# A change to a kernel

A Trainium2 kernel in raw Bass. Each change is traced through the code before it is run; then its result is given, and at the end why.

## The inputs

From the reference program:

~~~python
D_MODEL = 1024
BATCH = 1
SEQ = 512
DEPTH = 1
HEAD_DIM = 64
HEADS_PER_GROUP = 4
DILATION_GROUPS = ((128, 1), (512, 4), (2048, 16))
N_GROUPS = len(DILATION_GROUPS)
N_ATTN_HEADS = N_GROUPS * HEADS_PER_GROUP
ATTN_WIDTH = N_ATTN_HEADS * HEAD_DIM
ATTN_OUT_WIDTH = HEADS_PER_GROUP * HEAD_DIM
QUERY_BLOCK = 128
CONV_WIDTH = D_MODEL // 2
CONV_KERNEL = 31
N_BRANCHES = 2
SPLIT_POINTS = (ATTN_WIDTH, 2 * ATTN_WIDTH, 3 * ATTN_WIDTH, 3 * ATTN_WIDTH + 2 * CONV_WIDTH)
IN_COLS = 3 * ATTN_WIDTH + 2 * CONV_WIDTH + N_BRANCHES * D_MODEL
N_BUCKETS = 32
MAX_DISTANCE = 2048
N_EXPERTS = 16
N_EXPERT_GROUPS = 4
EXPERTS_PER_GROUP = N_EXPERTS // N_EXPERT_GROUPS
TOP_K = 2
D_FF_EXPERT = D_MODEL
MOE_BLOCK = 128
ALPHA = (2 * DEPTH) ** 0.25
BETA = (8 * DEPTH) ** -0.25
LN_EPS = 1e-5
kernel_name = "hybrid_dilated_attn_conformer_grouped_moe_deepnorm"
_drawn_inputs = setup_inputs
def setup_inputs(seed: int = 0) -> dict:
    key = jax.random.key(seed)
    ks = jax.random.split(key, 18)
    f32 = jnp.float32
    def nrm(k, shape, fan_in, scale=1.0):
        return jax.random.normal(k, shape, f32) * (scale * fan_in ** -0.5)
    def gain(k, shape):
        return 1.0 + 0.02 * jax.random.normal(k, shape, f32)
    def small(k, shape):
        return 0.02 * jax.random.normal(k, shape, f32)
    x = jax.random.normal(ks[0], (BATCH, SEQ, D_MODEL), f32)
    w_in = nrm(ks[1], (DEPTH, D_MODEL, IN_COLS), D_MODEL)
    w_in = w_in.at[..., 2 * ATTN_WIDTH:3 * ATTN_WIDTH].multiply(BETA)
    return {
        "x": x,
        "w_in": w_in,
        "w_attn_out": nrm(ks[2], (DEPTH, ATTN_OUT_WIDTH, D_MODEL), ATTN_OUT_WIDTH),
        "w_conv_out": nrm(ks[3], (DEPTH, CONV_WIDTH, D_MODEL), CONV_WIDTH),
        "w_o": nrm(ks[4], (DEPTH, D_MODEL, D_MODEL), D_MODEL, BETA),
        "conv_w": nrm(ks[5], (DEPTH, CONV_KERNEL, CONV_WIDTH), CONV_KERNEL),
        "conv_b": small(ks[6], (DEPTH, CONV_WIDTH)),
        "conv_ln_g": gain(ks[7], (DEPTH, CONV_WIDTH)),
        "conv_ln_b": small(ks[8], (DEPTH, CONV_WIDTH)),
        "ln_mix_g": gain(ks[9], (DEPTH, D_MODEL)),
        "ln_mix_b": small(ks[10], (DEPTH, D_MODEL)),
        "expert_w_gate_up": nrm(ks[11], (DEPTH, N_EXPERTS, D_MODEL, 2 * D_FF_EXPERT), D_MODEL, BETA),
        "expert_w_down": nrm(ks[12], (DEPTH, N_EXPERTS, D_FF_EXPERT, D_MODEL), D_FF_EXPERT, BETA),
        "ln_ffn_g": gain(ks[13], (DEPTH, D_MODEL)),
        "ln_ffn_b": small(ks[14], (DEPTH, D_MODEL)),
        "router_w": nrm(ks[15], (D_MODEL, N_EXPERTS), D_MODEL),
        "rel_bias": 0.5 * jax.random.normal(ks[16], (N_BUCKETS, N_ATTN_HEADS), f32),
    }
def setup_inputs(seed=0):
    import zlib
    import numpy as np
    out = dict(_drawn_inputs(seed))
    spreads = {}
    factors = {'conv_b': 6.404,
     'conv_ln_g': 25.363,
     'conv_ln_b': 64.631,
     'ln_ffn_g': 20.876,
     'ln_ffn_b': 21.752,
     'rel_bias': 20.761,
     'ln_mix_b': 2.702,
     'w_attn_out': 3.86}
    for name, (base, spread) in spreads.items():
        noise = np.random.default_rng([zlib.crc32(name.encode()), seed]).standard_normal(out[name].shape)
        drawn = base * np.exp(spread * noise) if base else spread * noise
        out[name] = __import__('jax').numpy.asarray(drawn.astype(out[name].dtype))
    for name, factor in factors.items():
        out[name] = (out[name] * factor).astype(out[name].dtype)
    return out
~~~

## The kernel

This version passes the check below. Parts that the changes do not touch are left out, as marked.

~~~python
from contextlib import ExitStack
import math
import numpy as np
import concourse.bass as bass
from concourse import mybir
F32 = mybir.dt.float32
F32R = mybir.dt.float32r
I32 = mybir.dt.int32
ALU = mybir.AluOpType
ACT = mybir.ActivationFunctionType
AX = mybir.AxisListType
P = 128
D = 1024
S = 512
NT = S // P
KT = D // P
HD = 64
# ... lines 18 to 20 left out
GW = HPG * HD
# ... lines 22 to 27 left out
NE = 16
# ... lines 29 to 34 left out
CH = 2048
CC = CH // KT
RM, HM = 3, 2
RE = 16
GU, DN = 8, 4
TAB = 32
MAXOV = TAB - 1 - NE
HALF = P // 2
STRIP = 32
STACK = 32 + HPG
FRONT = KT // 2
SHARE = (2, 3, 1, 1, 1, 4, 2, 6, 1, 3, 3, 3, 3, 3, 2, 2)
WIDE = 7
BY_PLACE = (0, 1, WIDE, 5, 9, 10, 11, 12, 13, 6, 14, 15, 2, 3, 4, 8)
FIXED = NE - 1
SECOND = TAB - 1
SKIP = 8 * S
STEPS = [(i, half) for i in range(FIXED) for half in ((None,) if SHARE[i] <= 3 else (0, 1))]
EXTRA = len(STEPS) - FIXED
# ... lines 54 to 60 left out
    i, half = STEPS[j]
# ... lines 62 to 66 left out
def downs(half):
    return DN if half is None else DN // 2
def chunk_places():
    gate, down, at = [], [], 0
    for j, (i, half) in enumerate(STEPS):
# ... lines 72 to 77 left out
GATE_AT, DOWN_AT, STATIC = chunk_places()
SPLIT = {GATE_AT[j] + c for j, (_, half) in enumerate(STEPS) if half is not None for c in range(gates(half))}
LATE = STATIC - 12 * FIXED
# ... lines 81 to 83 left out
    for half in range(2):
# ... lines 85 to 94 left out
NM = len(CHUNKS)
# ... lines 96 to 120 left out
    plan, at = {}, 0
# ... lines 122 to 133 left out
def build(nc, x, w_in, w_attn_out, w_conv_out, w_o, conv_w, conv_b, conv_ln_g, conv_ln_b,
# ... lines 135 to 137 left out
    with ctx:
        base = (nc.sbuf_base + 63) // 64 * 64
        KB = 1024
        def at(name, shape, dt, kb):
            return nc.alloc_sbuf_tensor_at(name, shape, dt, offset=base + int(kb * KB)).ap()
        def sem(name):
            return ctx.enter_context(nc.semaphore(name))
# ... lines 145 to 151 left out
        x1 = at("x1", [P, NT, D], F32, 88)
# ... lines 153 to 162 left out
        xt = at("xt", [P, NT, D], F32, 144)
# ... lines 164 to 171 left out
        lnm = at("lnm", [P, 2, D], F32, 116)
        csil = at("csil", [P, 2, S], F32, 128)
        RAW_KB = (184.5, 160, 168.5, 176.5, 152, 40, 48, 32, 56, 72, 64, 80, 0, 8, 16, 24)
        raw_e = [at(f"raw_e{s}", [P, CH], F32, RAW_KB[s]) for s in range(RE)]
        xe = [at(f"xe{s}", [P, D], F32, (104, 108)[s]) for s in range(2)]
        xe2 = at("xe2", [HALF, D], F32, 112)
        ye2 = at("ye2", [HALF, D], F32, 112)
        ye = [at(f"ye{s}", [P, D], F32, (116, 120)[s]) for s in range(2)]
        pe_sel = at("pe_sel", [P, 2, NT, P], F32, 128)
        wide = at("wide", [P, TAB, NE], F32, 132)
# ... lines 182 to 188 stand in the diff
        lnf = at("lnf", [P, 2, D], F32, RAW_KB[6])
        small = [194.5]
        def tiny(name, shape, dt=F32):
            n = int(np.prod(shape[1:])) * 4
            t = at(name, shape, dt, small[0])
            small[0] += (n + 31) // 32 * 32 / KB
            return t
        ident = tiny("ident", [P, P])
# ... lines 197 to 202 left out
        cst = tiny("cst", [P, 112])
# ... lines 204 to 207 left out
        stats = tiny("stats", [P, NT, 2, 6])
        mv = tiny("mv", [P, NT, 2])
# ... lines 210 to 224 left out
        gwt = tiny("gwt", [P, 2, NT])
# ... lines 226 to 231 left out
        warm = tiny("warm", [P, 1])
# ... lines 233 to 236 left out
        rows = tiny("rows", [P, NT, 2, 2], I32)
# ... lines 238 to 251 left out
        ps = ctx.enter_context(nc.psum_tensor("ps", [P, 8, S], F32)).ap()
# ... lines 253 to 257 left out
        raw_in_m = [sem(f"raw_in_m{s}") for s in range(RM)]
        SHARED = {5: 1, 6: 2, 7: 0}
        raw_in = [raw_in_m[SHARED[s]] if s in SHARED else sem(f"raw_in{s}") for s in range(RE)]
        M_USES = [len(range(SHARED[s], NM, RM)) if s in SHARED else 0 for s in range(RE)]
        front_in, front_hi, front_lo = sem("front_in"), sem("front_hi"), sem("front_lo")
        hi_ready, lo_ready = sem("hi_ready"), sem("lo_ready")
        chunk_used = sem("chunk_used")
        token_in = [sem(f"token_in{t}") for t in range(NT)]
        sq_in, tab_in, cw_in, ln_in, small_in = (sem(n) for n in
                                                       ("sq_in", "tab_in", "cw_in", "ln_in", "small_in"))
        cleared = sem("cleared")
        cw_T, cw_ready = sem("cw_T"), sem("cw_ready")
        xT_done, xh_ready, xl_ready = sem("xT_done"), sem("xh_ready"), sem("xl_ready")
        gt_mm, gt_sb, grow_out, gt_out, bm_in = (sem(n) for n in ("gt_mm", "gt_sb", "grow_out", "gt_out", "bm_in"))
        mix_split = sem("mix_split")
        proj_done, proj_evac, pair_used = sem("proj_done"), sem("proj_evac"), sem("pair_used")
        glu_sig, glu_done = sem("glu_sig"), sem("glu_done")
        conv_op = sem("conv_op")
        att_s, s_add, s_max, att_exp, r_den, att_p = (sem(n) for n in
                                                      ("att_s", "s_add", "s_max", "att_exp", "r_den", "att_p"))
        att_t, pt_evac, att_o, o_evac = sem("att_t"), sem("pt_evac"), sem("att_o"), sem("o_evac")
        ln_den, lse_ready, lse_T, mixv, mix_exp, mix_F, mixc, aT_sum, aT_hi, aT_ready = (
            sem(n) for n in ("ln_den", "lse_ready", "lse_T", "mixv", "mix_exp", "mix_F", "mixc", "aT_sum", "aT_hi",
                             "aT_ready"))
        cT_done, cstat, cnorm, cb_T, c_silu, c_hi, c_ready = (
            sem(n) for n in ("cT_done", "cstat", "cnorm", "cb_T", "c_silu", "c_hi", "c_ready"))
        sig1, sig0 = sem("sig1"), sem("sig0")
        mcv, mga, merged_sum, m_hi, m_ready = (sem(n) for n in ("mcv", "mga", "merged_sum", "m_hi", "m_ready"))
        xr_in, wo_done, wo_used, lnv, x1_ready = (
            sem(n) for n in ("xr_in", "wo_done", "wo_used", "lnv", "x1_ready"))
        x1_T, x1T_sb, logits, rv, r_exp, sel_ready, rank_mm, tables = (
            sem(n) for n in ("x1_T", "x1T_sb", "logits", "rv", "r_exp", "sel_ready", "rank_mm", "tables"))
        newton, residual = sem("newton"), sem("residual")
# ... lines 291 to 297 stand in the diff
        xe_late, second, xe_T, xt_ready = (sem(n) for n in ("xe_late", "second", "xe_T", "xt_ready"))
        silu_done, he_ready, he_T, hT_ready = (sem(n) for n in ("silu_done", "he_ready", "he_T", "hT_ready"))
        yc_ready, ye_ready, y_late, ye_free = (sem(n) for n in ("yc_ready", "ye_ready", "y_late", "ye_free"))
        y_out = [sem(f"y_out{s}") for s in range(2)]
# ... lines 302 to 309 stand in the diff
        wao_v = w_attn_out.rearrange("a (k p) c -> p (a k) c", p=P)
        wo_v = w_o.rearrange("a (k p) c -> p (a k) c", p=P)
        wgu_v = expert_w_gate_up.rearrange("a e (k p) c -> (a e) k p c", p=P)
        wgh_v = expert_w_gate_up.rearrange("a e (j k p) (t h c) -> (a e) h j p k t c", p=P, k=2, t=2, h=2)
        wdn_v = expert_w_down.rearrange("a e (c k p) n -> (a e) c p k n", p=P, k=2)
        x_v = x.rearrange("b (t p) d -> p (b t) d", p=P)
        out_v = out.rearrange("b (t p) d -> (b t) p d", p=P)
# ... lines 317 to 331 left out
            k = {"in": KT, "vpair": 4, "conv": CT, "attn": 2, "o": 2}[kind]
            return tile.rearrange("p (k c) -> p k c", k=k)
        def rows_of(i):
            n = slots_of(i)
            flat = xt_strip[i % 2] if isinstance(i, int) else xt_strip[1]
            return flat[:, 0:KT * n].rearrange("p (k c) -> p k c", c=n)
# ... lines 338 to 343 stand in the diff
        @block.sync
        def _(sp):
            def fetch(slot, src):
                dst = raw_e[slot]
                if len(src.shape) == 3:
                    dst = dst.rearrange("p (k c) -> p k c", k=2)
                sp.dma_start(dst, src).then_inc(raw_in[slot], 16)
            def fetch_half(slot, src):
                dst = raw_e[slot].rearrange("p (k t c) -> p k t c", k=2, t=2)
                for k in range(2):
                    sp.dma_start(dst[:, k], src[:, k]).then_inc(raw_in[slot], 16)
            def gate_source(e, half, c):
                if isinstance(e, int):
                    return wgu_v[e, c] if half is None else wgh_v[e, half, c]
                if half is None:
                    return wgu_v[bass.ds(e, 1)].rearrange("a c p n -> (a c) p n")[c]
                return wgh_v[bass.ds(e, 1)].rearrange("a h j p k t c -> (a h) j p k t c")[half][c]
            def down_source(e, c):
                return wdn_v[e, c] if isinstance(e, int) else wdn_v[bass.ds(e, 1)].rearrange(
                    "a c p k n -> (a c) p k n")[c]
            def load(p, src):
                sp.wait_ge(chunk_used, p - RE + 1)
                if p in SPLIT:
                    fetch_half(p % RE, src)
                else:
                    fetch(p % RE, src)
            def load_late(p, slot, src):
                sp.wait_ge(chunk_used, p - 11)
                fetch(slot, src)
            sp.dma_start(ident, c_square[0]).then_inc(sq_in, 16)
            for t in range(NT):
                sp.dma_start(xt[:, t], x_v[:, t]).then_inc(token_in[t], 16)
            for n in range(NM):
# ... lines 377 to 388 left out
                dst, src = in_tiles(raw_m[n % RM], n), mixer_source(n)
                if n == 0:
                    sp.dma_start(dst[:, 0:FRONT], src[:, 0:FRONT]).then_inc(front_in, 16)
                    dst, src = dst[:, FRONT:], src[:, FRONT:]
                sp.dma_start(dst, src).then_inc(raw_in_m[n % RM], 16)
# ... lines 394 to 409 left out
            for j in range(2, len(STEPS)):
# ... lines 411 to 415 left out
                before, part = STEPS[j - 1]
                for c in range(downs(part)):
                    load(DOWN_AT[j - 1] + c, down_source(ids[before], DN // 2 * (part or 0) + c))
            nblk = sp.value_load(eti[0:1, TAB:TAB + 1], min_val=0, max_val=MAXOV) + NE
# ... lines 420 to 446 left out
        def _(pool):
# ... lines 448 to 471 left out
            pool.dma_start(cst, c_square[3, :, 0:112]).then_inc(small_in, 16)
# ... lines 473 to 476 left out
            pool.dma_start(x1, x_v).then_inc(xr_in, 16)
            for j, v in enumerate((ln_mix_g, ln_mix_b)):
                pool.dma_start(lnm[:, j], bass.AP(v.tensor, 0, [[0, P], [1, D]])).then_inc(ln_in, 16)
# ... lines 480 to 484 left out
            for t in range(NT):
                pool.wait_ge(ln1_scaled, t + 1)
                pool.dma_start(x1n_v[t], x1[:, t]).then_inc(x1n_out, 16)
# ... lines 488 to 500 left out
            def scatter(i):
                n = min(slots_of(i), P)
                pool.wait_ge(ye_ready, i + 1)
# ... lines 504 to 520 left out
            for i in range(1, FIXED - 1):
                gather(i + 2)
                scatter(i - 1)
            scatter(FIXED - 2)
            pool.wait_ge(tables, 1)
            nblk = pool.value_load(eti[0:1, TAB:TAB + 1], min_val=0, max_val=MAXOV) + NE
            pool.wait_ge(y_out[0], FIXED // 2 * 16)
            pool.sem_inc(ye_free, 1)
            def store_last(i, copies):
                pool.tensor_copy(sidx[0:HALF], slots[0:HALF, bass.ds(2 * i + 1, 1)]).then_inc(pidx, 1)
                pool.wait_ge(ye_ready, i + 1)
                pool.sem_inc(steps_begun, 1)
                pool.wait_ge(pidx, copies)
                pool.sem_inc(steps_begun, 1)
                store_rows(sidx[0:HALF], ye[0][0:HALF], y_late)
                pool.wait_ge(y_late, (i - FIXED + 2) * 16)
                pool.sem_inc(ye_free, 1)
            with pool.Fori(FIXED, nblk) as i:
                pool.wait_ge(xe_T, i)
                pool.sem_inc(steps_begun, 1)
                pool.tensor_copy(gidx[0:HALF], slots[0:HALF, bass.ds(2 * i + 2, 1)]).then_inc(pidx, 1)
                pool.wait_ge(pidx, (i - FIXED) * 2 + 1)
                pool.sem_inc(steps_begun, 1)
                fetch_rows(xe[1][0:HALF], gidx[0:HALF], x1n, xe_late)
# ... lines 545 to 559 stand in the diff
                pe.matmul(dst, a1, b1, start=first, stop=False)
                pe.matmul(dst, a2, b2, start=False, stop=False)
            def with_lo(dst, a, b, last):
                return pe.matmul(dst, a, b, start=False, stop=last)
            pe.wait_ge(pool_set, 1)
            for _ in range(9):
                pe.matmul(ps[:, 7, 0:P], ones, ones, start=True, stop=True)
            pe.wait_ge(sq_in, 16)
            for t in range(NT):
                pe.wait_ge(token_in[t], 16)
                for k in range(KT):
                    mm = pe.transpose(ps[:, k, t * P:(t + 1) * P], xt[:, t, k * P:(k + 1) * P], ident)
# ... lines 572 to 574 left out
            for _ in range(8):
                pe.transpose(ps[:, 0, 0:P], xt[:, 0, 0:P], ident)
# ... lines 577 to 641 left out
            for s in range(58):
# ... lines 643 to 696 left out
                n, first, last = chunk_of_step(s)
# ... lines 698 to 725 left out
                if s in (12, 13):
                    g, half = 0, s - 12
                    for q in range(2):
                        i = 2 * half + q
                        dst = ps[:, bank, q * GW:(q + 1) * GW]
# ... lines 731 to 787 left out
            for place, (c, t) in enumerate(order):
# ... lines 789 to 802 left out
                for half in range(2):
                    if c == 0:
                        pe.wait_ge(mga, 2 * t + half + 1)
                    col = slice(half * 512, (half + 1) * 512)
                    for k in range(2):
                        kk = 2 * c + k
# ... lines 809 to 811 left out
                    for k in range(2):
                        kk = 2 * c + k
# ... lines 814 to 830 left out
            for t in range(NT - 1):
                rest = NT - 1 - t
                mm = pe.matmul(ps[:, 1, (t + 1) * NE:NT * NE].rearrange("p (t e) -> p t e", e=NE), ones,
                               sel[:, t].unsqueeze(1).to_broadcast([P, rest, NE]), start=False, stop=(rest == 1),
                               skip_group_check=True)
# ... lines 836 to 856 left out
            def transpose_rows(i, done):
                n = min(slots_of(i), P)
                if not (isinstance(done, int) and done == 0):
                    pe.wait_ge(hT_ready, done)
                if isinstance(i, int):
                    pe.wait_ge(xe_in[i % 2], (i + 1) // 2 * 16)
                else:
                    pe.wait_ge(xe_late, (i - FIXED) * 16)
                    pe.sem_inc(steps_begun, 1)
                src = xe[i % 2] if isinstance(i, int) else xe[1]
                for k in range(KT):
                    mm = pe.transpose(ps[:, 6 + k // 4, k % 4 * n:(k % 4 + 1) * n], src[0:n, k * P:(k + 1) * P],
                                      ident[0:n, 0:n])
                if isinstance(i, int) and i == WIDE:
                    pe.wait_ge(second, 16)
                    for k in range(KT):
                        mm = pe.transpose(ps[:, 5, k * HALF:(k + 1) * HALF], xe2[:, k * P:(k + 1) * P],
                                          ident[0:HALF, 0:HALF])
                mm.then_inc(xe_T, 1)
            def gate_chunk(i, c, w, xt, bank):
                for g in range(strips_of(i)):
                    for s in range(4):
                        at_ = slice(s * STRIP, (s + 1) * STRIP)
                        mm = pe.matmul(ps[at_, bank + g], xt[:, c, g * STRIP:(g + 1) * STRIP],
                                       w[:, s * 512:(s + 1) * 512], start=(c == 0), stop=(c == GU - 1))
                mm.then_inc(chunk_used, 1)
            def half_gate_chunk(i, c, w, xt, bank):
                for k in (2 * c, 2 * c + 1):
                    for g in range(strips_of(i)):
                        for s in range(4):
                            at_ = slice(s * STRIP, (s + 1) * STRIP)
                            col = k % 2 * D + s * 256
                            mm = pe.matmul(ps[at_, bank + g // 2, g % 2 * 256:(g % 2 + 1) * 256],
# ... lines 890 to 913 stand in the diff
            def transpose_hidden(j, rows):
                pe.wait_ge(he_ready, j + 1)
                pe.wait_ge(xt_ready, rows)
                if not isinstance(j, int):
                    pe.sem_inc(steps_begun, 1)
                for g in range(banks_of(j)):
                    for b in range(4):
                        mm = pe.transpose(ps[:, 6 + g // 2, (g % 2 * 4 + b) * HALF:(g % 2 * 4 + b + 1) * HALF],
                                          strip[HALF:P, g, b * P:(b + 1) * P], ident[HALF:P, HALF:P])
                mm.then_inc(he_T, 1)
            def first_block():
# ... lines 925 to 927 left out
                for c in range(GU):
# ... lines 929 to 933 left out
                    gate_chunk(0, c, raw_e[c], rows_of(0), gate_bank(0))
                    if c == GU - 3:
                        pe.wait_ge(row_sb, KT // 2)
                        transpose_rows(1, 0)
            def gate_up(j):
                i, half = STEPS[j]
# ... lines 940 to 942 left out
                for c in range(gates(half)):
                    p = GATE_AT[j] + c
                    pe.wait_ge(raw_in[p % RE], landed(p))
                    if half is None:
                        gate_chunk(i, c, raw_e[p % RE], rows_of(i), gate_bank(j))
                    else:
                        half_gate_chunk(i, c, raw_e[p % RE], rows_of(i), gate_bank(j))
                if half != 0:
                    transpose_rows(i + 1, j)
            def down(j):
                i, half = STEPS[j]
                pe.wait_ge(hT_ready, j + 1)
                if i > 0 and half != 1:
                    pe.wait_ge(ye_ready, i)
                for c in range(downs(half)):
# ... lines 958 to 967 stand in the diff
                for c in range(GU):
# ... lines 969 to 994 stand in the diff
                act.wait_ge(raw_in_m[n % RM], 16 * (n // RM + 1))
                if n == PAIR + HM:
                    act.wait_ge(pair_used, 2)
                elif HM <= n < 24 + HM:
                    act.wait_ge(proj_done, STEP_END[n - HM] + 1)
                elif n >= HM:
                    act.wait_ge(wo_used, n - HM - 23)
                act.activation(hi_m[n % HM], raw_m[n % RM], ACT.Copy).then_inc(hi_ready, 1)
            def deviation(t, wait, n, done):
                act.wait_ge(wait, n)
                act.activation(sd[:, t], mv[:, t, 1:2], ACT.Sqrt, bias=cst[:, 36:37]).then_inc(done, 1)
            act.wait_ge(sq_in, 16)
            cut_at = FRONT * CC
            for k in range(KT):
                act.wait_ge(xT_done, k + 1)
                act.activation(xh[:, k], ps[:, k], ACT.Copy).then_inc(xh_ready, 1)
                if k == 1:
                    act.wait_ge(front_in, 16)
                    act.activation(hi_m[0][:, 0:cut_at], raw_m[0][:, 0:cut_at], ACT.Copy).then_inc(front_hi, 1)
            act.wait_ge(raw_in_m[0], 16)
            act.activation(hi_m[0][:, cut_at:], raw_m[0][:, cut_at:], ACT.Copy).then_inc(hi_ready, 1)
            def evacuate(s):
# ... lines 1017 to 1023 left out
                elif s in (12, 13):
                    act.activation(vv[0][:, 2 * (s - 12):2 * (s - 12) + 2],
                                   ps[:, s % 2].rearrange("p (i c) -> p i c", i=2), ACT.Copy).then_inc(proj_evac, 1)
                elif s in PAIR_STEPS:
                    act.activation(vv[1][:, s - 18], ps[:, s % 2, 0:GW], ACT.Copy)
                    act.activation(vv[2][:, s - 18], ps[:, s % 2, GW:2 * GW], ACT.Copy).then_inc(proj_evac, 1)
                elif s in QKV_STEPS:
# ... lines 1031 to 1034 left out
                    act.activation(qk[:, g % 2, r // 2, r % 2], ps[:, s % 2], ACT.Copy,
                                   scale=HD ** -0.5 if r < 2 else 1.0).then_inc(proj_evac, 1)
                elif s in G1_STEPS:
                    act.activation(sg1[:, s - 26], ps[:, s % 2], ACT.Copy).then_inc(proj_evac, 1)
                elif s in G0_STEPS:
                    if s == 34:
                        act.wait_ge(att_s, UNITS)
                    act.activation(sg0[:, s - 34], ps[:, s % 2], ACT.Copy).then_inc(proj_evac, 1)
# ... lines 1043 to 1052 left out
            def probs_T(u):
# ... lines 1054 to 1058 left out
                act.activation(pT[:, 0:w * S], ps[:, 4:4 + w].rearrange("p a c -> p (a c)"), ACT.Copy).then_inc(pt_evac, 1)
            def outputs_T(u):
# ... lines 1061 to 1065 left out
                act.activation(tokens(oT[:, g], g, i), src, ACT.Copy).then_inc(o_evac, 1)
            for s in range(58):
                n, first, last = chunk_of_step(s)
# ... lines 1069 to 1095 left out
                if s == 37:
                    act.wait_ge(mix_split, 2)
                    for row in (0, 32):
                        act.activation(pairs_r[row:row + HPG], spair, ACT.Copy).then_inc(mix_split, 1)
                if s == 39:
                    act.wait_ge(mixv, 10)
                    act.activation(lsR[0:HPG], lsT, ACT.Copy).then_inc(mix_split, 1)
                    for j in range(CT):
# ... lines 1104 to 1109 left out
                        act.activation(ch[:, j], csil[:, j % 2], ACT.Copy).then_inc(c_hi, 1)
# ... lines 1111 to 1113 left out
                if s == 42:
                    for m in range(2):
                        act.wait_ge(aT_sum, m + 1)
                        act.activation(aTh[:, m], oT[:, 0, m], ACT.Copy).then_inc(aT_hi, 1)
# ... lines 1118 to 1120 left out
                if s >= 51:
                    act.wait_ge(merged_sum, s - 50)
                    act.activation(xh[:, s - 51], sg1[:, s - 51], ACT.Copy).then_inc(m_hi, 1)
# ... lines 1124 to 1126 left out
            act.activation(xh[:, KT - 1], sg1[:, KT - 1], ACT.Copy).then_inc(m_hi, 1)
# ... lines 1128 to 1135 left out
            def standardise(t):
                act.wait_ge(nmr_ready, t + 1)
                act.activation(x1[:, t], x1[:, t], ACT.Identity, scale=rstd[:, t], bias=nmr[:, t]).then_inc(ln1_scaled, 1)
# ... lines 1139 to 1144 left out
            deviation(NT - 1, lnv, 4 * NT, lsd)
            z_T(NT - 1)
            act.activation(warm, cst[:, 36:37], ACT.Exp)
# ... lines 1148 to 1151 left out
            def silu(j, used):
                act.wait_ge(chunk_used, used)
                if not (isinstance(j, int) and j == 0):
# ... lines 1155 to 1157 left out
            def rows(i):
                act.wait_ge(xe_T, i)
                n = min(slots_of(i), P)
                dst = rows_of(i)
                for k in range(KT):
                    ins = act.activation(dst[:, k, 0:n], ps[:, 6 + k // 4, k % 4 * n:(k % 4 + 1) * n], ACT.Identity,
                                         scale=gb[:, 0, k:k + 1], bias=gb[:, 1, k:k + 1])
                if isinstance(i, int) and i == WIDE:
                    for k in range(KT):
                        ins = act.activation(dst[:, k, P:P + HALF], ps[:, 5, k * HALF:(k + 1) * HALF], ACT.Identity,
                                             scale=gb[:, 0, k:k + 1], bias=gb[:, 1, k:k + 1])
                ins.then_inc(xt_ready, 1)
            def output(i, used):
                n = strips_of(i)
# ... lines 1172 to 1178 stand in the diff
                    for g in range(n):
                        for o in range(2):
                            ins = act.activation(wide_rows(i, g, o),
                                                 ps[o * STRIP:(o + 1) * STRIP, g // 2, g % 2 * 256:(g % 2 + 1) * 256],
                                                 ACT.Copy)
                ins.then_inc(yc_ready, 1)
            n0 = slots_of(0)
            def picked(pair):
                act.wait_ge(row_T, pair + 1)
                for k in (2 * pair, 2 * pair + 1):
                    ins = act.activation(rows_of(0)[:, k], ps[:, 6 + pair % 2, k % 2 * P:k % 2 * P + n0], ACT.Identity,
                                         scale=gb[:, 0, k:k + 1], bias=gb[:, 1, k:k + 1])
                ins.then_inc(row_sb, 1)
            for pair in range(KT // 2):
                picked(pair)
            act.activation(warm, cst[:, 36:37], ACT.Silu)
            rows(1)
            silu(0, GU)
            for j in range(1, len(STEPS)):
                i, half = STEPS[j]
                silu(j, GATE_AT[j] + gates(half))
                if half != 0:
                    rows(i + 1)
                before, part = STEPS[j - 1]
                if part != 0:
                    output(before, DOWN_AT[j - 1] + downs(part))
            act.wait_ge(tables, 1)
            nblk = act.value_load(eti[0:1, TAB:TAB + 1], min_val=0, max_val=MAXOV) + NE
            with act.Fori(FIXED, nblk) as i:
# ... lines 1208 to 1220 stand in the diff
                    act.activation(ot[t], ot[t], ACT.Copy, scale=rstd[:, t]).then_inc(fin_s, 1)
        @block.vector
        def _(dve):
            def cut(n):
                dve.wait_ge(hi_ready, n + 1)
                dve.tensor_tensor(lo_m[n % HM], raw_m[n % RM], hi_m[n % HM].bitcast(F32), ALU.subtract).then_inc(lo_ready, 1)
            def inverse(t, root, done):
                r = rstd[:, t]
                dve.tensor_scalar(nw[:, t], mv[:, t, 1:2], EPS, None, ALU.add).then_inc(newton, 1)
# ... lines 1230 to 1258 left out
            for k in range(KT):
                dve.wait_ge(xh_ready, k + 1)
                dve.tensor_tensor(xl[:, k], ps[:, k], xh[:, k].bitcast(F32), ALU.subtract).then_inc(xl_ready, 1)
                if k == FRONT - 1:
                    dve.wait_ge(front_hi, 1)
                    dve.tensor_tensor(lo_m[0][:, 0:cut_at], raw_m[0][:, 0:cut_at], hi_m[0][:, 0:cut_at].bitcast(F32),
                                      ALU.subtract).then_inc(front_lo, 1)
            dve.wait_ge(hi_ready, 1)
            dve.tensor_tensor(lo_m[0][:, cut_at:], raw_m[0][:, cut_at:], hi_m[0][:, cut_at:].bitcast(F32),
                              ALU.subtract).then_inc(lo_ready, 1)
            def add_bias(u):
# ... lines 1270 to 1276 left out
                dst = sc[:, u % 2, :, :, 0:w]
                bias = bm12[:, g - 1] if g else bm if w > P else bm[:, :, :, P:2 * P]
                src = ps[:, 2:4, 0:2 * w].rearrange("p a (m w) -> p a m w", m=2)
                dve.tensor_tensor(dst, src, bias, ALU.add).then_inc(s_add, 1)
# ... lines 1281 to 1293 left out
            def mix(ins):
                mix_at[0] += 1
                ins.then_inc(mixv, 1)
                dve.wait_ge(mixv, mix_at[0])
            def merge_lo(d):
                dve.wait_ge(m_hi, d + 1)
                dve.tensor_tensor(xl[:, d], sg1[:, d], xh[:, d].bitcast(F32), ALU.subtract).then_inc(m_ready, 1)
            for s in range(59):
                n, first, last = chunk_of_step(min(s, 57))
# ... lines 1303 to 1404 left out
            def centre(t, rows, par, chain, done):
                dve.wait_ge(chain, 4 * t + 4)
                dve.scalar_tensor_tensor(rows, rows, mv[:, t, 0:1], par[:, 0], ALU.subtract, ALU.mult).then_inc(done, 1)
            def scale(t, rows, par, centred, inv, done):
# ... lines 1409 to 1411 left out
            def moments(t, rows, chain, at):
                dve.wait_ge(chain, at)
                for h in range(2):
                    dve.bn_stats(stats[:, t, h], rows[:, h * 512:(h + 1) * 512]).then_inc(chain, 1)
                dve.wait_ge(chain, at + 2)
                dve.bn_aggr(mv[:, t], stats[:, t]).then_inc(chain, 1)
# ... lines 1418 to 1436 left out
            for t in range(NT):
                dve.wait_ge(logits, t + 1)
                ins = dve.scalar_tensor_tensor(pr[:, t], ps[:, 2 * t, 0:NE], rstd[:, t, 0:1], lshift, ALU.mult, ALU.add)
# ... lines 1440 to 1508 left out
            def slot_addresses():
                first, more, which = dest[:, 0], dest[:, 1], dest[:, 2]
# ... lines 1511 to 1529 left out
            def block_table():
                at_ = iota[:, 0:TAB].unsqueeze(2).to_broadcast([P, TAB, NE])
# ... lines 1532 to 1539 left out
                link(dve.tensor_tensor(etf[:, FIXED:FIXED + NE], etf[:, FIXED:FIXED + NE], tmp, ALU.add))
                dve.tensor_copy(eti, etf).then_inc(tables, 1)
            def select(i):
                for t in range(NT):
                    ins = dve.tensor_scalar(pe_sel[:, i, t], iota, rank[:, t, i:i + 1], sel[:, t, i:i + 1],
                                            ALU.is_equal, ALU.mult)
                ins.then_inc(sel_blk, 1)
# ... lines 1547 to 1555 left out
            def two_banks(bank, parts=slice(0, P)):
                return ps[parts, bank:bank + 2].rearrange("p a c -> p (a c)")
            def multiply(j):
                n, bank = banks_of(j), gate_bank(j)
                dve.wait_ge(silu_done, j + 1)
                gate = strip[HALF:P, 0:n]
                dve.tensor_tensor(gate, gate, ps[HALF:P, bank:bank + n], ALU.mult).then_inc(he_ready, 1)
# ... lines 1563 to 1579 stand in the diff
                            ins = dve.tensor_tensor(dst[g * STRIP:(g + 1) * STRIP, o * 512:(o + 1) * 512],
                                                    ps[at_, g], strip[at_, g], ALU.add)
                else:
                    for g in range(n):
                        for o in range(2, 4):
                            ins = dve.tensor_copy(wide_rows(i, g, o),
                                                  ps[o * STRIP:(o + 1) * STRIP, g // 2, g % 2 * 256:(g % 2 + 1) * 256])
                ins.then_inc(ye_ready, 1)
            def gain_shift(t):
                dve.tensor_tensor(x1[:, t], x1[:, t], lnm[:, 0], ALU.mult).then_inc(ln1_gain, 1)
                dve.wait_ge(ln1_gain, t + 1)
                dve.tensor_tensor(x1[:, t], x1[:, t], lnm[:, 1], ALU.add).then_inc(x1_ready, 1)
                dve.wait_ge(x1_ready, t + 1)
                dve.tensor_scalar(x1[:, t], x1[:, t], ALPHA, None, ALU.mult).then_inc(residual, 1)
# ... lines 1594 to 1598 left out
            block_table()
            slot_addresses()
            gate_weights()
            multiply(0)
            hidden(0)
            dve.wait_ge(ln_in, 32)
            dve.wait_ge(row_T, KT // 2)
# ... lines 1606 to 1639 stand in the diff
    if dist < exact:
        return dist
    v = np.log(np.float32(dist) / np.float32(exact)) / np.float32(math.log(MAXDIST / exact)) * np.float32(NBUCKET - exact)
    return min(exact + int(v), NBUCKET - 1)
def constants():
    sq = np.zeros((5, P, P), np.float32)
    sq[0] = np.eye(P)
# ... lines 1647 to 1651 left out
    for place, at in enumerate(BY_PLACE):
# ... lines 1653 to 1698 left out
~~~

## The check

Each version is built for the chip and then run in the instruction-level simulator with its race detector on. The run must end, and the outputs must be finite and agree with the reference within bounds. A version can fail by a data race, a semaphore race, a deadlock, NaN or inf, wrong values, a read of memory that it has not written, or a refusal by the build. The simulator fills memory that was never written with NaN and refuses most reads of bytes that still belong to an earlier tile. The race detector takes semaphore waits and drains, with what follows from them, as order. Queue order serves between TensorE's matmuls and transposes, except in the row-tile case below; on another engine it does not order a compute instruction's write after an earlier compute instruction's read, whatever the distance. It also counts as data races, when nothing orders them, two engines on one PSUM bank and 32-partition quadrant, reads included; two matmuls from different row tiles of one tiling mode into one bank and quadrant; and two Pool instructions in which different Q7 cores both read or both write the same 16 partitions, the cores being counted from each operand's start partition. A wait on an engine's compute instruction covers its earlier compute instructions. Most reads of SBUF or PSUM bytes last written under another tensor's name are refused, padding included.

## Change 1, to the kernel above

~~~diff
--- before.py
+++ after.py
@@ -182,7 +182,8 @@
         wide2 = at("wide2", [P, TAB, NE], F32, 134)
         x1T = [at("x1T0", [P, D], F32, 128), at("x1T1", [P, D], F32, 132)]
         strip = at("strip", [P, 3, 512], F32, 136)
-        hT = at("hT", [P, 3, 4, 2, STRIP], F32, 142)
+        hT = [at(f"hT{s}", [P, 3, 4, 2, STRIP], F32, (142, 148)[s]) for s in range(2)]
+        gate_diag = at("gate_diag", [P, 2, NT, P], F32, 130)
         xt_strip = [at(f"xt_strip{s}", [P, KT * (3, 6)[s] * STRIP], F32, (145, 124)[s]) for s in range(2)]
         yt = [at(f"yt{t}", [P, 2, D], F32, (0, 8, 16, 24)[t]) for t in range(NT)]
         ot = [at(f"ot{t}", [P, D], F32, 32 + 4 * t) for t in range(NT)]
@@ -291,7 +292,8 @@
         ln1_scaled, ln1_gain = sem("ln1_scaled"), sem("ln1_gain")
         rwv, rw_sum, nmr_ready = sem("rwv"), sem("rw_sum"), sem("nmr_ready")
         row_T, row_sb, x1n_out = (sem(n) for n in ("row_T", "row_sb", "x1n_out"))
-        fin_w, fin_0, fin_last = sem("fin_w"), sem("fin_0"), sem("fin_last")
+        diag_ready, sum_ready, fin_last, hT_moved = (
+            sem(n) for n in ("diag_ready", "sum_ready", "fin_last", "hT_moved"))
         pool_set, lnf_in = sem("pool_set"), sem("lnf_in")
         idv, sel_blk, idx_mm = (sem(n) for n in ("idv", "sel_blk", "idx_mm"))
         xe_in = [sem(f"xe_in{s}") for s in range(2)]
@@ -302,8 +304,8 @@
         slots_clear, dest_ready, slots_out, slots_in, pidx = (
             sem(n) for n in ("slots_clear", "dest_ready", "slots_out", "slots_in", "pidx"))
         steps_begun = sem("steps_begun")
-        fin_s, fin_a, fv, fin_ready, lgv, crstd, lrstd, frstd, csd, lsd, fsd = (
-            sem(n) for n in ("fin_s", "fin_a", "fv", "fin_ready", "lgv", "crstd", "lrstd", "frstd", "csd", "lsd", "fsd"))
+        fin_s, fv, fin_ready, lgv, crstd, lrstd, frstd, csd, lsd, fsd = (
+            sem(n) for n in ("fin_s", "fv", "fin_ready", "lgv", "crstd", "lrstd", "frstd", "csd", "lsd", "fsd"))
         out_st = sem("out_st")
         win_v = w_in.rearrange("a (k p) c -> p (a k) c", p=P)
         wco_v = w_conv_out.rearrange("a (k p) c -> p (a k) c", p=P)
@@ -338,6 +340,7 @@
         def wide_rows(i, g, o):
             tile = ye[i % 2] if g < 4 else ye2
             return tile[g % 4 * STRIP:(g % 4 + 1) * STRIP, o * 256:(o + 1) * 256]
+        SUM_BANK = (2, 4, 6, 0)
         def landed(p):
             return 16 * (M_USES[p % RE] + p // RE + 1 + sum(q in SPLIT for q in range(p % RE, p + 1, RE)))
         block = ctx.enter_context(nc.Block())
@@ -545,15 +548,6 @@
                 pool.sem_inc(steps_begun, 1)
                 store_last(i - 1, (i - FIXED) * 2 + 2)
             store_last(nblk - 1, (nblk - FIXED) * 2 + 1)
-            pool.wait_ge(residual, 1)
-            pool.wait_ge(lnf_in, 32)
-            for t in range(1, NT + 1):
-                if t < NT:
-                    pool.wait_ge(fin_w, t)
-                    pool.tensor_tensor(ot[t], yt[t][:, 0], x1[:, t], ALU.add).then_inc(fin_a, 1)
-                if t >= 2:
-                    pool.wait_ge(fin_s, t - 1)
-                    pool.tensor_tensor(ot[t - 2], ot[t - 2], lnf[:, 1], ALU.add).then_inc(fin_ready, 1)
         @block.tensor
         def _(pe):
             def with_hi(dst, a1, b1, a2, b2, first):
@@ -890,24 +884,34 @@
                                            xt[:, k, g * STRIP:(g + 1) * STRIP], w[:, col:col + 256],
                                            start=(k == 0 and g % 2 == 0), stop=(k == KT - 1), skip_group_check=True)
                 mm.then_inc(chunk_used, 1)
-            def down_chunk(i, c, w):
+            def down_chunk(i, c, w, h):
                 for g in range(strips_of(i)):
                     for k in range(2):
                         for o in range(2):
                             at_ = slice((2 * k + o) * STRIP, (2 * k + o + 1) * STRIP)
                             kk = 2 * c + k
-                            mm = pe.matmul(ps[at_, g], hT[:, g, kk % 4, kk // 4],
+                            mm = pe.matmul(ps[at_, g], h[:, g, kk % 4, kk // 4],
                                            w[:, k * D + o * 512:k * D + (o + 1) * 512],
                                            start=(c == 0), stop=(c == DN - 1))
                 mm.then_inc(chunk_used, 1)
-            def half_down_chunk(i, half, c, w):
+            def last_down_chunk(c, w, h):
+                for k in (2 * c, 2 * c + 1):
+                    for g in range(SHARE[FIXED]):
+                        for s in range(4):
+                            at_ = slice(s * STRIP, (s + 1) * STRIP)
+                            col = k % 2 * D + s * 256
+                            mm = pe.matmul(ps[at_, 0, g * 256:(g + 1) * 256], h[:, g, k % 4, k // 4],
+                                           w[:, col:col + 256], start=(k == 0 and g == 0), stop=(k == KT - 1),
+                                           skip_group_check=True)
+                mm.then_inc(chunk_used, 1)
+            def half_down_chunk(i, half, c, w, h):
                 for k in (2 * c, 2 * c + 1):
                     for g in range(strips_of(i)):
                         for s in range(4):
                             at_ = slice(s * STRIP, (s + 1) * STRIP)
                             col = k % 2 * D + s * 256
                             mm = pe.matmul(ps[at_, g // 2, g % 2 * 256:(g % 2 + 1) * 256],
-                                           hT[:, g // 2, g % 2 * 2 + k % 2, k // 2], w[:, col:col + 256],
+                                           h[:, g // 2, g % 2 * 2 + k % 2, k // 2], w[:, col:col + 256],
                                            start=(half == 0 and k == 0 and g % 2 == 0), stop=(half == 1 and k == 3),
                                            skip_group_check=True)
                 mm.then_inc(chunk_used, 1)
@@ -958,10 +962,13 @@
                     p = DOWN_AT[j] + c
                     pe.wait_ge(raw_in[p % RE], landed(p))
                     if half is None:
-                        down_chunk(i, c, raw_e[p % RE])
+                        down_chunk(i, c, raw_e[p % RE], hT[j % 2])
                     else:
-                        half_down_chunk(i, half, c, raw_e[p % RE])
-            USES = [M_USES[s] + STATIC // RE + sum(q in SPLIT for q in range(s, STATIC, RE)) for s in range(RE)]
+                        half_down_chunk(i, half, c, raw_e[p % RE], hT[j % 2])
+                    if c == downs(half) - 2 and j + 1 < len(STEPS):
+                        following, part = STEPS[j + 1]
+                        transpose_hidden(j + 1, following if part == 0 else following + 1)
+            USES = [M_USES[s] + len(range(s, STATIC, RE)) + sum(q in SPLIT for q in range(s, STATIC, RE)) for s in range(RE)]
             def late_gate_up(i):
                 pe.wait_ge(xt_ready, i)
                 pe.wait_ge(he_ready, i + EXTRA)
@@ -969,26 +976,45 @@
                     pe.wait_ge(raw_in[c], (i - FIXED + USES[c] + 1) * 16)
                     gate_chunk(i, c, raw_e[c], rows_of(i), gate_bank(i))
                 transpose_rows(i + 1, i + EXTRA)
-            def late_down(i, first, nth):
+            def late_down(i, first, nth, h, following=None):
                 pe.wait_ge(hT_ready, i + EXTRA + 1)
                 pe.wait_ge(ye_ready, i)
+                if following is not None:
+                    pe.wait_ge(hT_moved, following - FIXED + 1)
+                    pe.sem_inc(steps_begun, 1)
                 for c in range(DN):
                     pe.wait_ge(raw_in[first + c], (nth + USES[first + c]) * 16)
-                    down_chunk(i, c, raw_e[first + c])
+                    last_down_chunk(c, raw_e[first + c], h)
+                    if following is not None and c == DN - 2:
+                        transpose_hidden(following + EXTRA, following + 1)
             first_block()
             transpose_hidden(0, 1)
             for j in range(1, len(STEPS)):
-                i, half = STEPS[j]
                 gate_up(j)
                 down(j - 1)
-                transpose_hidden(j, i if half == 0 else i + 1)
             pe.wait_ge(tables, 1)
             nblk = pe.value_load(eti[0:1, TAB:TAB + 1], min_val=0, max_val=MAXOV) + NE
             with pe.Fori(FIXED, nblk) as i:
                 late_gate_up(i)
-                late_down(i - 1, GU, i - FIXED + 1)
-                transpose_hidden(i + EXTRA, i + 1)
-            late_down(nblk - 1, 0, nblk - FIXED + 1)
+                late_down(i - 1, GU, i - FIXED + 1, hT[0], i)
+            late_down(nblk - 1, 0, nblk - FIXED + 1, hT[1])
+            def add_rows(t, rows, stationary, last):
+                for half in range(2):
+                    mm = pe.matmul(ps[:, SUM_BANK[t] + half], stationary, rows[:, half * 512:(half + 1) * 512],
+                                   start=False, stop=last)
+                    if last:
+                        mm.then_inc(sum_ready, 1)
+            pe.wait_ge(residual, NT)
+            pe.wait_ge(diag_ready, 1)
+            pe.wait_ge(ye_ready, nblk)
+            for t in range(NT):
+                for half in range(2):
+                    pe.matmul(ps[:, SUM_BANK[t] + half], ident, x1[:, t, half * 512:(half + 1) * 512],
+                              start=True, stop=False)
+            for t in range(NT):
+                pe.wait_ge(token_in[t], 32)
+                add_rows(t, yt[t][:, 0], gate_diag[:, 0, t], False)
+                add_rows(t, yt[t][:, 1], gate_diag[:, 1, t], True)
         @block.scalar
         def _(act):
             def cut(n):
@@ -1172,7 +1198,13 @@
                 act.wait_ge(chunk_used, used)
                 if not (isinstance(i, int) and i == 0):
                     act.wait_ge(ye_ready, i)
-                if n <= 3:
+                if not isinstance(i, int):
+                    act.wait_ge(ye_free, i - FIXED + 2)
+                    for g in range(n):
+                        for o in range(2):
+                            ins = act.activation(ye[0][g * STRIP:(g + 1) * STRIP, o * 256:(o + 1) * 256],
+                                                 ps[o * STRIP:(o + 1) * STRIP, 0, g * 256:(g + 1) * 256], ACT.Copy)
+                elif n <= 3:
                     ins = act.activation(strip[0:HALF, 0:n], ps[HALF:P, 0:n], ACT.Copy)
                 else:
                     act.wait_ge(y_out[i % 2], i // 2 * 16)
@@ -1208,13 +1240,10 @@
                 silu(i + EXTRA, i * 12 + LATE + GU)
                 rows(i + 1)
                 output(i - 1, i * 12 + LATE + GU + DN)
+            act.activation(warm, cst[:, 36:37], ACT.Sqrt)
             output(nblk - 1, nblk * 12)
             for t in range(NT):
-                if t + 1 < NT:
-                    act.wait_ge(token_in[t + 1], 32)
-                    act.activation(yt[t + 1][:, 0], yt[t + 1][:, 0], ACT.Copy, scale=gwt[:, 0, t + 1:t + 2]
-                                   ).then_inc(fin_w, 1)
-                deviation(t, fv, 4 * t + 4, fsd)
+                deviation(t, fv, 3 * t + 3, fsd)
                 if t + 1 < NT:
                     act.wait_ge(frstd, 3 * t + 3)
                     act.wait_ge(lgv, t + 1)
@@ -1563,17 +1592,26 @@
             def hidden(j):
                 n = banks_of(j)
                 dve.wait_ge(he_T, j + 1)
-                dve.tensor_copy(hT[:, 0:n].rearrange("p g b h c -> p (g b h c)"), two_banks(6)[:, 0:n * 256]
+                dst = hT[j % 2] if isinstance(j, int) else hT[1]
+                dve.tensor_copy(dst[:, 0:n].rearrange("p g b h c -> p (g b h c)"), two_banks(6)[:, 0:n * 256]
                                 ).then_inc(hT_ready, 1)
-            def output(i):
+            def output(i, used=None):
                 n = strips_of(i)
                 dst = ye[i % 2] if isinstance(i, int) else ye[0]
-                dve.wait_ge(yc_ready, i + 1)
+                if isinstance(i, int):
+                    dve.wait_ge(yc_ready, i + 1)
+                else:
+                    dve.wait_ge(chunk_used, used)
+                    dve.wait_ge(ye_free, i - FIXED + 2)
+                if isinstance(i, int) and i >= 2:
+                    dve.wait_ge(y_out[i % 2], i // 2 * 16)
                 if not isinstance(i, int):
-                    dve.wait_ge(ye_free, i - FIXED + 2)
-                elif i >= 2:
-                    dve.wait_ge(y_out[i % 2], i // 2 * 16)
-                if n <= 3:
+                    for g in range(n):
+                        for o in range(2, 4):
+                            ins = dve.tensor_copy(ye[0][g * STRIP:(g + 1) * STRIP, o * 256:(o + 1) * 256],
+                                                  ps[o * STRIP:(o + 1) * STRIP, 0, g * 256:(g + 1) * 256])
+                    dve.wait_ge(yc_ready, i + 1)
+                elif n <= 3:
                     for g in range(n):
                         for o in range(2):
                             at_ = slice(o * STRIP, (o + 1) * STRIP)
@@ -1606,34 +1644,42 @@
             dve.wait_ge(x1n_out, 16 * NT)
             for t in range(NT):
                 gain_shift(t)
+            dve.engine_nop().then_inc(hT_moved, 1)
+            for k in range(2):
+                for t in range(NT):
+                    ins = dve.tensor_scalar(gate_diag[:, k, t], ident, gwt[:, k, t:t + 1], None, ALU.mult)
+            ins.then_inc(diag_ready, 1)
             for j in range(1, len(STEPS)):
                 multiply(j)
+                hidden(j)
                 before, part = STEPS[j - 1]
                 if part != 0:
                     output(before)
-                hidden(j)
             dve.wait_ge(tables, 1)
             nblk = dve.value_load(eti[0:1, TAB:TAB + 1], min_val=0, max_val=MAXOV) + NE
             with dve.Fori(FIXED, nblk) as i:
                 multiply(i + EXTRA)
-                output(i - 1)
                 hidden(i + EXTRA)
-            output(nblk - 1)
-            dve.wait_ge(residual, NT)
+                output(i - 1, i * 12 + LATE + GU + DN)
+                dve.wait_ge(hT_ready, i + EXTRA + 1)
+                dve.tensor_copy(hT[0][:, 0:SHARE[FIXED]], hT[1][:, 0:SHARE[FIXED]]).then_inc(hT_moved, 1)
+            output(nblk - 1, nblk * 12)
             dve.wait_ge(lnf_in, 32)
+            def add_shift(t):
+                dve.wait_ge(fin_s, t + 1)
+                dve.tensor_tensor(ot[t], ot[t], lnf[:, 1], ALU.add).then_inc(fin_ready, 1)
             for t in range(NT):
-                o = ot[t]
-                dve.wait_ge(token_in[t], 32)
-                if t == 0:
-                    dve.scalar_tensor_tensor(o, yt[t][:, 0], gwt[:, 0, t:t + 1], x1[:, t], ALU.mult, ALU.add
-                                             ).then_inc(fin_0, 1)
-                    dve.wait_ge(fin_0, 1)
-                else:
-                    dve.wait_ge(fin_a, t)
-                dve.scalar_tensor_tensor(o, yt[t][:, 1], gwt[:, 1, t:t + 1], o, ALU.mult, ALU.add).then_inc(fv, 1)
-                moments(t, o, fv, 4 * t + 1)
-                centre(t, o, lnf, fv, lgv)
+                for half in range(2):
+                    dve.wait_ge(sum_ready, 2 * t + half + 1)
+                    dve.bn_stats(stats[:, t, half], ps[:, SUM_BANK[t] + half]).then_inc(fv, 1)
+                dve.wait_ge(fv, 3 * t + 2)
+                dve.bn_aggr(mv[:, t], stats[:, t]).then_inc(fv, 1)
+                dve.wait_ge(fv, 3 * t + 3)
+                dve.scalar_tensor_tensor(ot[t], two_banks(SUM_BANK[t]), mv[:, t, 0:1], lnf[:, 0], ALU.subtract, ALU.mult
+                                         ).then_inc(lgv, 1)
                 inverse(t, fsd, frstd)
+                if t > 0:
+                    add_shift(t - 1)
             scale(NT - 1, ot[NT - 1], lnf, lgv, frstd, fin_last)
 def bucket(dist):
     exact = NBUCKET // 2
~~~

### Trace

1. Hunks in order.
 - SBUF: `hT` becomes two tiles at 142 and 148 KB; new `gate_diag` at 130 KB.
 - Semaphores: `fin_w`, `fin_0` and `fin_a` go; `diag_ready`, `sum_ready` and `hT_moved` arrive.
 - `SUM_BANK = (2, 4, 6, 0)` is added.
 - Pool: the final adds are removed.
 - PE: down chunks take `h`; new `last_down_chunk` writes bank 0; `transpose_hidden` moves inside the down loops; final sums go to PSUM bank pairs.
 - ACT: late `output` writes `ye[0]` directly; final scaling of `yt` is removed.
 - DVE: late `output` writes the other half of `ye[0]`; `gate_diag` is built; `hT[1]` is copied to `hT[0]`; final statistics read PSUM.

2. Do the new tiles overlap live ones? `hT` is 3·4·2·32·4 = 3072 B, so 142–145 and 148–151 KB. `xt_strip0` is 8·96·4 = 3072 B at 145–148, and `raw_e[4]` begins at 152. `xt` (144–160) belongs to the opening transposes. `gate_diag` is 2·4·128·4 = 4096 B at 130–134; `xt_strip1` is 6144 B at 124–130. The bytes of `gate_diag` earlier held `pe_sel` (128–132) and `wide` (132–134). PE's reads of `pe_sel` precede the row results, which `dve.wait_ge(row_T, KT // 2)` awaits. DVE's reads of `wide` are older than `gain_shift`, whose `dve.wait_ge(ln1_gain, t + 1)` covers earlier DVE work. Among printed tiles the layout holds; some allocations are left out.

3. Which hidden buffer does the first late down read? `SHARE` over the first 15 entries exceeds 3 at index 5 (4) and index 7 (6), so `EXTRA` = 2 and there are 17 steps. Step 16 writes `hT[16 % 2]` = `hT[0]`. The loop's `late_down(i - 1, ..., hT[0], i)` reads that for i = 15. The parity fits.

4. Static steps: `down(j-1)` now ends with `transpose_hidden(j)` before its last chunk. It waits `he_ready` j+1, from `multiply(j)`, which needs `silu(j)`, which needs the gate chunks of j. `gate_up(j)` was issued before, so no cycle. `hidden(j)` writes `hT[j%2]`, last read by `down(j-2)`. It waits `he_T` j+1, posted by a PE transpose after those matmuls. The transposes overwrite banks 6 and 7 only after `pe.wait_ge(hT_ready, j)` in `down(j-1)` and the `xt_ready` wait. This part is ordered.

5. The late `hT` rotation. The nop makes `hT_moved` 1. At i = 15 PE waits for 15−15+1 = 1, runs `late_down(14)` with `hT[0]`, and transposes step 17 at c = 2. DVE's `hidden(17)` writes `hT[1]`; after `output(14)` it waits `hT_ready` 18 and copies to `hT[0]`, making `hT_moved` 2. That copy follows a wait for all of down 14's chunks, so PE has finished reading `hT[0]`. At i = 16 PE waits for 2 before its transposes, so the next write of `hT[1]` follows the copy's read. For the last block, `late_down(nblk-1, ..., hT[1])` waits `hT_ready` nblk+2. No deadlock or overwrite appears here.

6. Is `last_down_chunk` sound? At k = 0, g = 0, each s starts its own quadrant of bank 0. At g = 1 the bits are clear, so it overwrites, as the Trainium skill's PSUM page describes for groups with disjoint columns. The later k values accumulate and k = 7 stops. The index `h[:, g, k % 4, k // 4]` equals the old kk mapping. Quadrant s holds output columns s·256 on, and the copies put `o * 256` from partitions `o * STRIP`. Values agree. ACT reads quadrants 0 and 1, DVE 2 and 3, so these two readers share no bank and quadrant.

7. How is completion of the late `ye[0]` announced? ACT writes columns 0–511 and does `ins.then_inc(yc_ready, 1)`. DVE runs, in program order:
 `dve.wait_ge(chunk_used, used)`, `dve.wait_ge(ye_free, ...)`, four `ins = dve.tensor_copy(ye[0]...)` for o = 2, 3, then `dve.wait_ge(yc_ready, i + 1)`, and finally `ins.then_inc(ye_ready, 1)`.
 The question is which instruction carries the increment. `ins` is the last `tensor_copy`, issued before the `yc_ready` wait. Nothing new is issued after that wait. The increment therefore fires when DVE's copy completes, whatever ACT has done. The wait holds only later DVE instructions. In the static paths the same wait stands ahead of the copies, so there the increment does follow ACT.

8. Who relies on it? Pool's `store_last(i, ...)` does `pool.wait_ge(ye_ready, i + 1)`, then waits its own `pidx`, then `store_rows(sidx[0:HALF], ye[0][0:HALF], y_late)`. That DMA reads all of `ye[0]` rows 0–63, ACT's columns included. Pool's loop also waits `xe_T`, which comes from PE, and `xe_late`-side DMAs; none derives from `yc_ready`. Concretely for i = 15: ACT `output(14)` and DVE `output(14)` both wait `chunk_used` 15·12 + LATE + 12 and `ye_free` 1. DVE's copies finish, `ye_ready` becomes 15, and Pool may start the store while ACT's four activations are still writing. Nothing orders ACT's writes before the DMA read. The loop runs at least once, because `nblk` is at least NE = 16 and `FIXED` is 15; a final `store_last(nblk - 1, ...)` repeats the pattern.

9. Does another wait rescue it? ACT's `ye_ready` wait in `output` is for the previous block. PE's `ye_ready` waits do not reach Pool with ACT's completion of this block. `ye_free` goes from Pool to ACT, the wrong direction. So the suspicion stands.

10. A second consequence lies in PSUM. At the end PE waits `ye_ready` nblk, `residual` and `diag_ready`, then starts matmuls into banks including `SUM_BANK[3]` = 0. ACT's final reads of bank 0, quadrants 0 and 1, are no longer covered by `ye_ready`. The later `token_in` waits come after those start matmuls. This too is unordered. Inside the loop the next block's `he_ready` follows a later ACT `silu`, so there PE is ordered behind ACT.

11. Final sums otherwise: `x1` with `ident` starts each bank, `yt` rows with `gate_diag` accumulate, and each half posts `sum_ready`, matching `2 * t + half + 1`. `fv` counts 3 per token, matching `deviation(t, fv, 3 * t + 3, fsd)`. Removing Pool's adds leaves no waiter on `fin_a` or `fin_w`; `fin_ready` is now incremented by `add_shift` for t = 0–2 on DVE.

12. Weighing: the misplaced increment leaves ACT's `ye[0]` writes unordered against Pool's scatter on every run, since the late path always executes. No earlier deadlock, refusal or wrong index was found. The forecast is a data race on `ye[0]`, with the bank 0 conflict behind it.

Verdict before the run: it fails with a data race (chance of passing: 5 in 100).

### Result

The version failed with a data race.

~~~text
PsumBankConflict: PSUM bank conflict (core 0): PE WRITE(ps) and the earlier Activation READ(ps) both use PSUM bank 0, partitions 0-31, and nothing orders them: the earlier instruction is Activation instruction #396 and engine PE is only synchronized with Activation instructions through #393.
Prior Instruction I-7878 : ACT Activation out=[dt.float32@ye0_104_set+32768:[[1024, 32], [1, 256]]] in=[dt.float32@ps_set+256:[[4096, 32], [1, 256]], 0, 1, 0] func=ActivationFunctionType.Copy 
Current Instruction I-7057 :  PE Matmult wait:S[raw_in0]>=R[PE_tmp_7054] out=[dt.float32@ps_set:[[4096, 32], [1, 256]]] in=[dt.float32@raw_e0_84_set:[[2048, 128], [1, 256]], dt.float32@hT1_113_set:[[768, 128], [1, 32]]] start_tensor_calc=True stop_tensor_calc=False tile_size=(128, 32) tile_position=(0, 0) 
~~~

## Trying a fix

Step 7 found this fault. `ye_ready` leaves with DVE's copy, before the `yc_ready` wait. The final `late_down(nblk - 1, ...)`, named by `raw_e0` and `hT1`, therefore rewrites bank 0, partitions 0-31, beside Activation #396, the g = 1, o = 0 read of the previous block. PE is ordered only through #393.

~~~diff
--- before.py
+++ after.py
@@ -1604,4 +1604,5 @@
                     dve.wait_ge(chunk_used, used)
                     dve.wait_ge(ye_free, i - FIXED + 2)
+                    dve.wait_ge(yc_ready, i + 1)
                 if isinstance(i, int) and i >= 2:
                     dve.wait_ge(y_out[i % 2], i // 2 * 16)
@@ -1611,5 +1612,4 @@
                             ins = dve.tensor_copy(ye[0][g * STRIP:(g + 1) * STRIP, o * 256:(o + 1) * 256],
                                                   ps[o * STRIP:(o + 1) * STRIP, 0, g * 256:(g + 1) * 256])
-                    dve.wait_ge(yc_ready, i + 1)
                 elif n <= 3:
                     for g in range(n):
~~~

The copy that raises `ye_ready` now starts after ACT's last read of bank 0 and its last write of `ye[0]`. That orders the final down, the final sums and Pool's store. No cycle arises, since ACT's output waits on nothing from DVE's same output. Counts and space stay as they were. The remaining risk is a second fault in the final sums, which the first run may not have reached; it looks modest. Chance of passing: 83 in 100.

The patched version passed the check.

The check passed, which bears out the misplaced increment; the patched version was not run on a chip. The patch cures the fault and adds more order than needed: all four late copies now wait for ACT, although only `ye_ready` needs that order, so the overlap of the two engines' copies of one block is given up. The direct writes into `ye[0]` stay. Step 10's final sums and step 8's store got no run of their own.

## Why change 1 failed

A wait orders only the instructions issued after it, so an increment on an earlier copy does not carry it. Before the change, DVE waited on `yc_ready` ahead of its output instructions, and `ye_ready` covered ACT. A chip is exposed too: the Trainium skill's PSUM page says a TensorE write and a ScalarE read together in one bank and quadrant raise `PSUM_COLLISION` and mostly give the read wrong data (not run).

The trace in hindsight. Step 7 decided it. The message names another victim than step 8's store of `ye[0]`: PE's write of bank 0 in the last down.

Step 10 is false in "the next block's `he_ready` follows a later ACT `silu`, so there PE is ordered behind ACT". Trip i waits `he_ready` i + 2, which follows a `silu` issued before `output(i - 2)`. From the second trip on, `hT_moved` gives the order, because its copy comes after the `yc_ready` wait; in the first trip the static `output` does. The step thus passed over the post-loop `late_down`, where `following` is None and the `hT_moved` wait is skipped.

Step 12 put the race on `ye[0]` first, "with the bank 0 conflict behind it"; the report is a bank 0 conflict, and in the last down, not in step 10's final sums. Step 8's Pool wait on `xe_late`-side DMAs is not in the printed lines, where PE is the one that waits on `xe_late`; its conclusion does not depend on that. The store race and the final-sum conflict of step 10 likely existed too (no run shows them); the patched version has neither. Step 2 rested partly on left-out allocations.

To carry over. When two engines fill one buffer and one of them posts the shared completion, check that the instruction carrying the increment is issued after the wait on the other engine, or that every consumer has another wait that covers that engine. Check each consumer, including the copy of the loop body after the loop that skips a wait.
